# A change to a kernel

A Trainium2 kernel in Tile. Each change is traced through the code before it is run; then its result is given, and at the end why.

## The inputs

From the reference program:

~~~python
D_MODEL = 1024
BATCH = 1
SEQ = 512
DEPTH = 1
ATTN_GROUPS = ((128, 1), (512, 4), (2048, 16))
N_ATTN_GROUPS = 3
HEADS_PER_GROUP = 8
HEAD_DIM_A = 64
ATTN_GROUP_WIDTH = HEADS_PER_GROUP * HEAD_DIM_A
ATTN_QKV_WIDTH = N_ATTN_GROUPS * ATTN_GROUP_WIDTH
DN_HEADS = 8
DN_HEAD_DIM = 128
DN_WIDTH = DN_HEADS * DN_HEAD_DIM
CONV_WIDTH = 4
CHUNK = 64
N_EXPERT_GROUPS = 4
EXPERTS_PER_GROUP = 4
N_EXPERTS = N_EXPERT_GROUPS * EXPERTS_PER_GROUP
TOP_K = 2
D_EXPERT = 256
PLE_DIM = 256
EPS = 1e-6
IN_WIDTHS = (3 * ATTN_QKV_WIDTH, 3 * DN_WIDTH, DN_WIDTH, DN_HEADS, DN_HEADS, D_MODEL, D_MODEL)
IN_TOTAL = 3 * ATTN_QKV_WIDTH + 4 * DN_WIDTH + 2 * DN_HEADS + 2 * D_MODEL
DEPTH_2 = 2
LN_EPS = 1e-5
CONV_WIDTH_2 = 512
CONV_K = 31
N_HEADS = 8
QK_NOPE_DIM = 64
QK_ROPE_DIM = 32
V_HEAD_DIM = 64
Q_LORA_RANK = 256
KV_LORA_RANK = 128
ROPE_BASE = 10000.0
Q_BLOCK = 128
ATTN_WIDTH = N_HEADS * V_HEAD_DIM
IN_EVEN = 2 * CONV_WIDTH_2 + Q_LORA_RANK + KV_LORA_RANK + QK_ROPE_DIM
def setup_inputs(seed=0):
    out = dict(first_inputs(seed))
    for name, value in second_inputs(seed + 1).items():
        if name != "x":
            out[name + "_2"] = value
    return out
def setup_inputs(seed=0):
    import zlib
    import numpy as np
    out = dict(_drawn_inputs(seed))
    spreads = {}
    factors = {'b_router_group': 8.0, 'l1_mix_norm_2': 2.808, 'l1_a_re_2': 6.339}
    for name, (base, spread) in spreads.items():
        noise = np.random.default_rng([zlib.crc32(name.encode()), seed]).standard_normal(out[name].shape)
        drawn = base * np.exp(spread * noise) if base else spread * noise
        out[name] = __import__('jax').numpy.asarray(drawn.astype(out[name].dtype))
    for name, factor in factors.items():
        out[name] = (out[name] * factor).astype(out[name].dtype)
    return out
~~~

## The kernel

This version passes the check below. Parts that the changes do not touch are left out, as marked.

~~~python
from contextlib import ExitStack
import numpy as np
import concourse.bass as bass
import concourse.tile as tile
from concourse import mybir
import concourse._compat as _compat
def _quiet(msg, *args, **kwargs):
    pass
_compat.warn_once_per_call_stack = _quiet
_compat.log.warn_once_per_call_stack = _quiet
try:
    bass.log.warn_once_per_call_stack = _quiet
# ... lines 13 to 19 left out
OP = mybir.AluOpType
AX = mybir.AxisListType
PSUM = bass.MemoryType.PSUM
P = 128
S = 512
D = 1024
KD = D // P
NEG = -1.0e30
MAGIC = float(0x5F3759DF)
# ... lines 29 to 36 stand in the diff
LATE = 15
def _cols(w, idx=None):
    w = np.asarray(w)
    if idx is not None:
        w = w[:, idx]
    k, m = w.shape
    return np.ascontiguousarray(
        w.reshape(k // P, P, m // P, P).transpose(2, 1, 0, 3).reshape(m // P, P, k)
# ... lines 45 to 82 left out
def _param_list(g):
    out = []
    def add(name, a):
        out.append((name, np.ascontiguousarray(a)))
# ... lines 87 to 104 left out
    add("l0_qn", _vec(g("l0_q_norm_2")))
    add("l0_kvn", _vec(g("l0_kv_norm_2")))
# ... lines 107 to 120 left out
def pack(inp):
# ... lines 122 to 163 left out
    rope = np.ones((P, S), np.float32)
    rope[64:80] = rope[80:96] = np.cos(ang)
    rope[96:112], rope[112:128] = -np.sin(ang), np.sin(ang)
    a["rope"] = rope
# ... lines 168 to 178 left out
class Kern:
    def __init__(self, ctx, tc, ins, out, poff, dbg=None):
        self.ctx, self.tc, self.nc, self.I, self.O = ctx, tc, tc.nc, ins, out
# ... lines 182 to 189 left out
    def pool(self, name, bufs, space=None, side=None):
# ... lines 191 to 197 left out
    def V(self, name, i=0, n=1):
        o = self.poff[name]
        return self.par[:, o + i : o + i + n]
    def rsqrt(self, pool, v, n, tag):
        nc = self.nc
        a = pool.tile([P, n], F32, tag=tag + "a", name=tag + "a")
        y = pool.tile([P, n], F32, tag=tag + "y", name=tag + "y")
        nc.vector.tensor_scalar(a.bitcast(I32), v.bitcast(I32), 1, None, op0=OP.arith_shift_right)
        nc.vector.tensor_scalar(y.bitcast(I32), a.bitcast(I32), -1.0, MAGIC, op0=OP.mult, op1=OP.add)
        for _ in range(3):
            nc.vector.tensor_mul(a, y, y)
            nc.vector.scalar_tensor_tensor(a, a, -0.5, v, op0=OP.mult, op1=OP.mult)
            nc.vector.scalar_tensor_tensor(y, a, 1.5, y, op0=OP.add, op1=OP.mult)
        return y
    def rows(self, ps, cols, first=True, rep=P):
        nc = self.nc
        for b, c in enumerate(cols):
# ... lines 215 to 218 left out
    def wslab(self, src, cols, pool_lo=False, raw=None):
        nc = self.nc
        if raw is None:
            raw = self.wp.tile([P, cols], F32, tag="wraw", name="wraw", **self.raw_bufs)
            nc.sync.dma_start(raw, src)
        hi = self.wp.tile([P, cols], F32R, tag="whi", name="whi")
        lo = self.wp.tile([P, cols], F32R, tag="wlo", name="wlo")
        nc.scalar.copy(hi, raw)
# ... lines 227 to 231 left out
    def gemm(self, ps, hi, lo, ah, al, kt, first=True, last=True, m=P):
# ... lines 233 to 239 left out
    def split(self, src, hi, lo, scale=1.0):
        nc = self.nc
        if isinstance(scale, float) and scale == 1.0:
            nc.scalar.copy(hi, src)
            nc.vector.tensor_sub(lo, src, hi.bitcast(F32))
        else:
            nc.scalar.activation(hi, src, AF.Copy, scale=scale)
            nc.vector.scalar_tensor_tensor(lo, src, scale, hi.bitcast(F32), op0=OP.mult, op1=OP.subtract)
# ... lines 248 to 251 left out
        ps = self.pm.tile([P, S], F32, tag="mm", name="mm")
        self.gemm(ps, hi, lo, self.xh, self.xl, KD)
        return ps
    def norm_in(self, gain, w=None, ms=()):
        for k in range(KD):
            self.norm_step(k, gain)
        self.lead = [self.xgemm(w, m) for m in ms]
        self.norm_end()
    def norm_step(self, k, gain):
        nc = self.nc
        self.split(self.x[k], self.xh[k], self.xl[k], self.V(gain, k))
        self.square_step(k)
    def norm_end(self):
        nc = self.nc
        r = self.rsqrt(self.sm, self.mean_square(1.0 / D), 4, "nr")
        self.rcol = r
        ps = self.pa.tile([P, S], F32, tag=self.ptag, name="rbp")
        self.rows(ps, [self.bcast(r[:, t : t + 1]) for t in range(4)])
        nc.scalar.copy(self.rb, ps)
    def square_step(self, k):
        nc = self.nc
        if k == 0:
            self.acc = self.sm.tile([P, S], F32, tag="acc", name="acc", bufs=1)
        self.sq = self.acc if k == 0 else self.sm.tile([P, S], F32, tag="sq", name="sq", bufs=2)
        nc.scalar.activation(self.sq, self.x[k], AF.Square)
        if 0 < k < KD - 1:
            (nc.gpsimd if self.pool_acc else nc.vector).tensor_add(self.acc, self.acc, self.sq)
    def mean_square(self, scale):
        nc = self.nc
        st = self.pa.tile([P, 4], F32, tag=self.ptag, name="st")
        self.tok_stat(st, (self.acc, self.sq))
        v = self.sm.tile([P, 4], F32, tag="nv", name="nv", bufs=2)
        nc.vector.tensor_scalar(v, st, scale, 1e-6, op0=OP.mult, op1=OP.add)
        return v
    def setup(self):
# ... lines 287 to 295 left out
        self.rb = cp.tile([P, S], F32, name="rb")
# ... lines 297 to 302 left out
                self.raw0 = self.wp.tile([P, D], F32, tag="wraw", name="wraw")
# ... lines 304 to 308 left out
        nc.scalar.activation(warm, self.ones[:, 0:1], AF.Square)
        self.idb = cp.tile([P, P], BF, name="idb")
        nc.vector.tensor_copy(self.idb, self.ident)
    def few_cols(self, wh, wl, n, ps=None):
        nc = self.nc
        if ps is None:
            ps = self.pm.tile([n, S], F32, tag="mm", name="mm")
            self.gemm(ps, wh, wl, self.xh, self.xl, KD, m=n)
        r = self.sm.tile([32, S], F32, tag="sq", name="fc", bufs=2)
        nc.scalar.copy(r[:n], ps)
# ... lines 319 to 322 left out
    def dn_scalars(self):
# ... lines 324 to 328 left out
        self.split(wba, wh, wl)
        ps = self.few_cols(wh, wl, 16)
# ... lines 331 to 335 left out
        th = t("bth")
        nc.scalar.activation(th, t1[:, :, 0:8], AF.Tanh, scale=0.5)
        nc.vector.tensor_scalar(self.beta, th, 0.5, 0.5, op0=OP.mult, op1=OP.add)
# ... lines 339 to 341 left out
        nc.scalar.activation(e, ab, AF.Exp, scale=-1.0)
# ... lines 343 to 367 left out
        self.be = t("be")
# ... lines 369 to 375 left out
    def dn_head(self, h):
        nc, dl, pa = self.nc, self.dl, self.pa
# ... lines 378 to 386 left out
        for j in range(3):
            ps = self.xgemm("w_dn", 3 * h + j)
            cin = self.cin
            nc.vector.tensor_mul(cin[:, 4:], ps, self.rb)
            y = T("cy")
            w = lambda i: self.V("conv_w", i * 24 + j * 8 + h)
            nc.scalar.activation(y, cin[:, 4 : 4 + S], AF.Copy, scale=w(3))
            for i in (2, 1, 0):
                nc.vector.scalar_tensor_tensor(y, cin[:, 1 + i : 1 + i + S], w(i), y, op0=OP.mult, op1=OP.add)
            th = T("cth")
            nc.scalar.activation(th, y, AF.Tanh, scale=0.5)
            o = T("s" + "qkv"[j])
            nc.vector.scalar_tensor_tensor(o, th, 1.0, y, op0=OP.add, op1=OP.mult)
            s.append(o)
# ... lines 401 to 409 left out
        q2 = T("cth")
        nc.scalar.activation(q2, pk, AF.Square)
        nc.vector.tensor_reduce(v[:, 4:8], c4(q2), axis=AX.X, op=OP.add)
        q2 = T("cth")
# ... lines 414 to 420 left out
        rq, rk = r[:, 0:4], r[:, 4:8]
# ... lines 422 to 432 left out
        kb, qd = self.sm.tile([P, S], F32, tag="acc", name="kb", bufs=1), T("qd")
# ... lines 434 to 451 left out
        at, aq = T("at"), T("aq")
# ... lines 453 to 460 left out
        x = self.sm.tile([P, S], F32, tag="sq", name="sub", bufs=2)
# ... lines 462 to 499 left out
        ps = ptile("pcps")
# ... lines 501 to 505 left out
        ps = ptile("pcps")
# ... lines 507 to 528 left out
                S1 = dl.tile([P, P], F32, tag="S", name="S", bufs=3)
# ... lines 530 to 544 left out
        q2 = T("xm")
# ... lines 546 to 548 left out
        nc.vector.tensor_reduce(v, c4(tokmajor(q2)), axis=AX.X, op=OP.add)
# ... lines 550 to 555 left out
        ps = ptile("orps")
# ... lines 557 to 559 left out
        ps = self.pm.tile([P, S], F32, tag="mm", name="mm")
        self.gemm(ps, hi, lo, self.xh, self.xl, KD)
        z, th = T("cy"), T("cth")
        nc.vector.tensor_mul(z, ps, self.rb)
        nc.scalar.activation(th, z, AF.Tanh, scale=0.5)
        nc.vector.scalar_tensor_tensor(z, th, 1.0, z, op0=OP.add, op1=OP.mult)
# ... lines 566 to 577 left out
        ps = self.pa.tile([P, S], F32, tag="aa", name="hrow", bufs=2)
# ... lines 579 to 581 left out
    def attention(self):
        for j in range(4):
            for g in range(3):
                yield from self.attn_pair(g, j)
            yield from self.attn_mix(j)
    def attn_pair(self, g, j):
        nc, at, pa = self.nc, self.at, self.pa
# ... lines 589 to 592 left out
        for i in range(3):
            hi, lo = self.wslab(self.I["w_qkv"][12 * g + 3 * j + i], D)
            ps = self.pm.tile([P, S], F32, tag="mm", name="mm")
# ... lines 596 to 607 left out
            q2 = at.tile([P, S], F32, tag="q2", name="q2")
            nc.scalar.activation(q2, x, AF.Square)
            st = ptile("qst")
# ... lines 611 to 618 left out
        ps = self.half_rows(at, r[:, 8:16])
        kn = at.tile([P, S], F32, tag="q2", name="kn")
        nc.vector.scalar_tensor_tensor(kn, k, self.gqk, ps, op0=OP.mult, op1=OP.mult)
        rq = at.tile([P, 4, 2], F32, tag="rq", name="rq")
# ... lines 623 to 626 left out
        for e in range(2):
            hs = slice(e * 64, e * 64 + 64)
# ... lines 629 to 676 left out
        for e, units, pt in jobs:
            hs = slice(e * 64, e * 64 + 64)
# ... lines 679 to 686 left out
    def attn_mix(self, j):
        nc, at, pa = self.nc, self.at, self.pa
        ms = [self.stat[0]]
# ... lines 690 to 702 left out
        mm = at.tile([P, 4, 2], F32, tag="mm_", name="mm_")
# ... lines 704 to 730 left out
    def branch(self):
        nc = self.nc
        for m in range(8):
            th = []
            for i in range(2):
                hi, lo = self.wslab(self.I["w_g"][2 * m + i], D)
                ps = self.pm.tile([P, S], F32, tag="mm", name="mm")
# ... lines 738 to 743 left out
            pA = self.pa.tile([P, S], F32, tag="aux", name="pA")
            self.gemm(pA, hi, lo, self.oah, self.oal, 4)
            hi, lo = self.wslab(self.I["w_brb"][m], D)
            pB = self.pa.tile([P, S], F32, tag="aux", name="pB")
# ... lines 748 to 758 left out
            ps = self.pm.tile([P, S], F32, tag="mm", name="mm")
# ... lines 760 to 772 left out
    def weave(self, *streams):
        for _ in self.interleave(*streams):
            pass
# ... lines 776 to 790 left out
                ps = self.pm.tile([P, S], F32, tag="mm", name="mm")
# ... lines 792 to 820 left out
                z = self.sm.tile([P, S], F32, tag="sq", name="zsq")
# ... lines 822 to 864 left out
    def moe(self, mixer):
# ... lines 866 to 899 left out
        pr = self.pa.tile([20, S], F32, tag="aux", name="prt")
# ... lines 901 to 923 left out
            ps = pool.tile([P, S], F32, tag=tag, name="mm")
# ... lines 925 to 935 left out
        for k in range(KD):
            ps = self.pa.tile([P, S], F32, tag="aux", name="yps")
# ... lines 938 to 941 left out
    def load_raw(self):
        if self.nraw < len(self.esrc):
# ... lines 944 to 946 left out
            raw = pool.tile([P, 1024], F32, tag=tag, name="wraw", **kw)
            self.nc.sync.dma_start(raw, self.esrc[self.nraw])
            self.raws.append(raw)
            self.nraw += 1
    def eslab(self, pool_lo=False):
# ... lines 952 to 956 left out
            hi = self.wp.tile([P, 1024], F32R, tag="whi", name="whi")
# ... lines 958 to 960 left out
        nc.scalar.copy(hi, raw)
# ... lines 962 to 966 left out
    def row_to_dram(self, k, ew, big, h2d):
# ... lines 968 to 970 left out
        ps = self.pa.tile([P, 4, P], F32, tag="aux", name="h2p")
        for b in range(4):
            nc.tensor.transpose(ps[:, b, :], xg[:, b * P : (b + 1) * P], self.ident)
        nc.scalar.copy(big[:, :, k * P : (k + 1) * P], ps)
# ... lines 975 to 977 left out
    def route(self, mp, pr, tri, onb, io, it):
        nc = self.nc
        ps = self.few_cols(None, None, 20, pr)
# ... lines 981 to 984 left out
        V = nc.vector
# ... lines 986 to 1011 left out
        pp = self.pa.tile([P, 4, 16], F32, tag="aux", name="posps")
# ... lines 1013 to 1023 left out
        V.tensor_reduce(pg, ge, axis=AX.X, op=OP.add)
        V.reciprocal(pg, pg)
        V.tensor_scalar(w1, e2, 1.0, None, op0=OP.add)
        V.reciprocal(w1, w1)
        pw = t("pw", 4)
        V.tensor_tensor(pw, ohg, bc(pg, 4), op=OP.mult)
        V.tensor_tensor(pw, pw, w1.rearrange("p (b g) -> p b g", g=5)[:, :, 1:], op=OP.mult)
        V.tensor_tensor(s2, o2, bc(e2, 4), op=OP.mult)
# ... lines 1032 to 1040 left out
        V.tensor_tensor(ct, co, bc(r2, 16), op=OP.mult)
# ... lines 1042 to 1048 left out
        V.scalar_tensor_tensor(posm, pp, 1.0, ec, op0=OP.add, op1=OP.mult)
        def places():
# ... lines 1051 to 1053 left out
            for i, o in enumerate((o1, o2)):
# ... lines 1055 to 1062 left out
    def experts(self, mp, ew, rp, big, route, h2d, ysd):
        nc, V = self.nc, self.nc.vector
# ... lines 1065 to 1067 left out
        def gather(e):
            sel = ew.tile([P, 4, N], BF, tag="sel", name="sel", bufs=1)
            V.tensor_tensor(sel, io[:, None, 1 : 1 + N].to_broadcast([P, 4, N]), posm[:, :, e : e + 1].to_broadcast([P, 4, N]), op=OP.is_equal)
            ps = pw = self.pa.tile([P, 8], F32, tag="aux", name="lps")
            if e < 2:
                pw = self.pa.tile([P, 8], F32, tag="aux", name="lpw")
# ... lines 1074 to 1087 left out
        x, a, at = self.expert_in(ew, g[0][0]), None, None
        for e in range(17):
            if e < 14:
                g.append(gather(e + 2))
# ... lines 1092 to 1094 left out
                ph = self.pm.tile([P, S], F32, tag="mm", name="mm")
# ... lines 1096 to 1109 left out
            if e - 1 < LATE:
                nc.scalar.copy(yo[:, 0:S], ps[0][0:N])
                nc.vector.tensor_copy(yo[:, S:], ps[1][0:N])
                nc.sync.dma_start(yv[0:N, e - 1, :], yo)
            else:
# ... lines 1115 to 1119 left out
                for j in range(2):
                    c = slice(j * S, (j + 1) * S)
                    self.split(ps[j][0:N], yh[0:N, c], yl[0:N, c])
                late.append((yh, yl, oh))
            if e == LATE:
                for b in range(4):
                    ys = []
                    for i in range(2):
# ... lines 1128 to 1130 left out
                        ys.append(y)
                    yt.append(ys)
        return late, yt
    def overflow(self, mp, h2d, pos, ec, co, onb):
        nc, V = self.nc, self.nc.vector
        pc = self.pa.tile([P, 16], F32, tag="aux", name="cntps")
# ... lines 1137 to 1139 left out
        V.tensor_reduce(mx, pc, axis=AX.X, op=OP.max)
        fl = mp.tile([P, 1], I32, name="ovf")
        V.tensor_scalar(fl, mx, float(CAP), None, op0=OP.is_gt)
        past = mp.tile([P, 4, 16], F32, name="past")
        V.tensor_scalar(past, pos, float(CAP), None, op0=OP.is_ge)
        V.tensor_mul(co, co, past)
        flag = nc.values_load(fl[0:1, 0:1], min_val=0, max_val=1)
        with self.tc.If(flag > 0):
            with self.pool("ov", 1) as op_:
                for k in range(KD):
# ... lines 1150 to 1152 left out
                    ps = self.pa.tile([P, S], F32, tag="aux", name="ovx")
                    for b in range(4):
                        nc.tensor.transpose(ps[:, b * P : (b + 1) * P], rows[:, b, k % 4 * P : (k % 4 + 1) * P], self.ident)
                    self.split(ps, self.xh[k], self.xl[k])
                own, self.wp = self.wp, op_
                for e in range(16):
                    cr = op_.tile([P, S], F32, tag="cr", name="cr")
                    nc.scalar.mul(cr, self.row_of(co[:, :, e]), 0.5)
                    V.tensor_mul(cr, cr, self.rb)
                    ah, al = [], []
                    for f in range(2):
                        pgu = [self.pm.tile([P, S], F32, tag="mm", name="mm") for _ in range(2)]
# ... lines 1165 to 1174 left out
                        V.tensor_mul(a, pgu[0], self.rb)
                        nc.scalar.activation(b, a, AF.Tanh, scale=0.5)
# ... lines 1177 to 1179 left out
                        ah.append(op_.tile([P, S], F32R, tag=f"oh{f}", name="oh"))
                        al.append(op_.tile([P, S], F32R, tag=f"ol{f}", name="ol"))
                        self.split(a, ah[f], al[f])
                    w0, l0 = self.wslab(self.I["w_ed"][e, 0], 1024)
                    r1 = op_.tile([P, D], F32, tag="r1", name="r1")
                    nc.sync.dma_start(r1, self.I["w_ed"][e, 1])
                    w1, l1 = op_.tile([P, D], F32R, tag="w1", name="w1_"), op_.tile([P, D], F32R, tag="l1", name="l1_")
                    self.split(r1, w1, l1)
                    for m in range(8):
                        ps = self.pm.tile([P, S], F32, tag="mm", name="mm")
                        c = slice(m * P, (m + 1) * P)
                        self.gemm(ps, w0[:, c], l0[:, c], ah[0:1], al[0:1], 1, last=False)
                        self.gemm(ps, w1[:, c], l1[:, c], ah[1:2], al[1:2], 1, first=False)
                        V.tensor_add(self.x[m], self.x[m], ps)
                self.wp = own
    def expert_in(self, ew, xe):
        nc, N = self.nc, CAP
        xth, xtl = (ew.tile([P, D], F32R, tag=t, name=t) for t in ("xth", "xtl"))
        for i in range(2):
            ps = self.pa.tile([P, 4 * N], F32, tag="aux", name="xeps")
# ... lines 1200 to 1202 left out
            self.split(ps, xth[:, c], xtl[:, c])
# ... lines 1204 to 1214 left out
    def expert_act(self, ew, ph, hw):
        nc, N = self.nc, CAP
        a = ew.tile([P, 256], F32, tag="ea", name="ea")
        nc.scalar.activation(a[0:N], ph[0:N, 0:256], AF.Tanh, scale=hw[0:N, 0:1])
# ... lines 1219 to 1221 left out
    def expert_mid(self, ew, a):
        nc, N = self.nc, CAP
        pt = self.pa.tile([P, 2 * N], F32, tag="aux", name="eat")
# ... lines 1225 to 1228 left out
        self.split(pt, ah, al)
# ... lines 1230 to 1232 left out
        ps = [self.pm.tile([P, S], F32, tag="mm", name="mm") for _ in range(2)]
# ... lines 1234 to 1241 left out
    def ple_in(self):
        nc, pp = self.nc, self.pp
        self.pe, ph, pl = [], [], []
        for k in range(2):
            r = self.sm.tile([P, S], F32, tag="sq", name="praw")
            nc.sync.dma_start(r, self.I["pT"][k])
            ph.append(pp.tile([P, S], F32R, name=f"ph{k}", bufs=1))
            pl.append(pp.tile([P, S], F32R, name=f"pl{k}", bufs=1))
            self.split(r, ph[k], pl[k])
        for m in range(8):
# ... lines 1252 to 1254 left out
            ps = self.pm.tile([P, S], F32, tag="mm", name="mm")
            self.gemm(ps, hi[:, c], lo[:, c], ph, pl, 2)
            t = pp.tile([P, S], F32, name=f"pe{m}", bufs=1)
            nc.scalar.copy(t, ps)
            self.pe.append(t)
# ... lines 1260 to 1263 left out
    def ple(self):
# ... lines 1265 to 1267 left out
        for m in range(8):
            ps = self.xgemm("w_pleg", m)
            t = pp.tile([P, S], F32, tag="t", name="t")
            nc.vector.tensor_mul(t, ps, self.rb)
            nc.scalar.activation(t, t, AF.Tanh, scale=0.5)
# ... lines 1273 to 1288 left out
    def tok_stat(self, ps, tiles, first=True, ncol=1):
        nc = self.nc
        for i, x in enumerate(tiles):
# ... lines 1292 to 1294 left out
    def row_of(self, cols):
        ps = self.pa.tile([P, S], F32, tag="aux", name="rowof")
        self.rows(ps, [self.bcast(cols[:, t : t + 1]) for t in range(4)])
        return ps
    def layer0(self):
        nc = self.nc
        self.norm_in("l0_norm", "w_l0", LEAD)
        self.lo_pool = False
        with ExitStack() as cx:
            self.ch, self.cl = self.xh, self.xl
# ... lines 1305 to 1351 stand in the diff
                    k1 = lp.tile([P, 8, S], F32, name="k1")
                    ps = proj(11)
# ... lines 1354 to 1365 stand in the diff
                        ps = self.pm.tile([P, S], F32, tag="mm", name="mm")
                        hi, lo = wk[1]
                        t = slice(b * P, (b + 1) * P)
                        nc.tensor.matmul(ps, kh[0][:, t], hi, start=True, stop=False)
# ... lines 1370 to 1382 stand in the diff
                        nc.vector.tensor_mul(q1[:, h, :], ps, mq)
                        yield 2.4
                    scale = 96 ** -0.5
                    mlo = lp.tile([P, P], BF, name="mlo")
                    mf = lp.tile([P, P], F32, name="mlof")
                    nc.sync.dma_start(mf, self.I["consts"][:, _COFF["m_lo"][0] : _COFF["m_lo"][0] + P])
                    nc.gpsimd.tensor_copy(mlo, mf)
                    def attend(hp):
                        ot = lp.tile([P, 4, 2, 64], F32, tag="ot", name="ot0", bufs=2)
                        for b in range(4):
# ... lines 1393 to 1396 left out
                            for es in ([[0, 1]] if b < 2 else [[0], [1]]):
                                n = len(es)
                                psc = self.pm.tile([P, n, S // n], F32, tag="mm", name="psc0")
                                for i, e in enumerate(es):
                                    h = 2 * hp + e
                                    nc.tensor.matmul(psc[:, i, :w], q1[:, h, b * P : w], k1[:, h, 0:w], start=i == 0, stop=False, skip_group_check=True)
# ... lines 1403 to 1406 left out
                                nc.vector.tensor_scalar(m, m, -scale, None, op0=OP.mult)
                                pe = lp.tile([P, n, S // n], F32, tag="pe", name="pe0", bufs=3)
                                ppt = self.pa.tile([P, n, S // n], F32, tag="aux", name="ppt0")
                                pt = lp.tile([P, n, S // n], F32, tag="pt", name="pt0", bufs=4)
                                for i, e in enumerate(es):
                                    nc.scalar.activation(pe[:, i, :w], psc[:, i, :w], AF.Exp, bias=mx[:, e : e + 1], scale=scale, accum_out=den[:, e : e + 1])
# ... lines 1413 to 1415 left out
                                nc.scalar.copy(pt[:, :, :w], ppt[:, :, :w])
                            nc.vector.reciprocal(den, den)
                            po = self.pa.tile([P, 2, 64], F32, tag="aux", name="po0")
# ... lines 1419 to 1424 left out
                        pot = self.pa.tile([P, S], F32, tag="aux", name="pot")
                        for b in range(4):
                            nc.tensor.transpose(pot[:, b * P : (b + 1) * P], ot[:, b].rearrange("p e n -> p (e n)"), self.ident)
                        self.split(pot, self.ch[4 + hp], self.cl[4 + hp])
                        yield 1.0
                    for hp in range(4):
                        yield from attend(hp)
# ... lines 1432 to 1456 stand in the diff
                    self.tok_stat(st, (acc, cb[3]))
                    mu = lp.tile([P, 4], F32, name="mu")
                    nc.vector.tensor_scalar(mu, st, 1.0 / 512, None, op0=OP.mult)
                    pmu = self.row_of(mu)
                    yield 2.0
# ... lines 1462 to 1468 stand in the diff
                                             start=(i == 0 and t == 0), stop=i == 3, skip_group_check=True)
                    v = lp.tile([P, 4], F32, name="lnv")
                    nc.vector.tensor_scalar(v, st, 1.0 / 512, 1e-5, op0=OP.mult, op1=OP.add)
                    yield 4.0
                    prs = self.row_of(self.rsqrt(lp, v, 4, "lnr"))
                    hg = lp.tile([P, 8], F32, name="hg")
                    nc.vector.tensor_scalar(hg[:, 0:4], self.V("l0_ln_g", 0, 4), 0.5, None, op0=OP.mult)
                    nc.vector.tensor_scalar(hg[:, 4:8], self.V("l0_ln_b", 0, 4), 0.5, None, op0=OP.mult)
                    for i in range(4):
                        nc.vector.tensor_mul(cb[i], cb[i], prs)
                        th = lp.tile([P, S], F32, tag="cth", name="cth1", bufs=2)
                        nc.scalar.activation(th, cb[i], AF.Tanh, scale=hg[:, i : i + 1], bias=hg[:, 4 + i : 5 + i])
                        nc.scalar.activation(cb[i], cb[i], AF.Identity, scale=self.V("l0_ln_g", i), bias=self.V("l0_ln_b", i))
# ... lines 1482 to 1488 stand in the diff
        self.norm_in(f"l{i}_ffn_norm", f"w_up{i}", LEAD)
        with self.pool(f"ffn{i}", 1) as fp:
            body = self.ffn_body(fp, i, parts)
            if other is None:
                self.weave((body, 1.0))
            else:
                self.weave((body, 338.0), other)
    def ffn_body(self, fp, i, parts):
# ... lines 1497 to 1502 left out
        for n in parts:
            ah, al = [], []
            for m in range(m0, m0 + n):
                c = []
                for j in range(2):
# ... lines 1508 to 1510 left out
                    nc.vector.tensor_mul(e[:, 2:], ps, self.rb)
                    y = fp.tile([P, S], F32, tag=f"fy{j}", name="fy", bufs=2)
                    w = lambda t: self.V(f"l{i}_fcw", t * 44 + f)
                    nc.scalar.activation(y, e[:, 2:], AF.Identity, scale=w(2), bias=self.V(f"l{i}_fcb", f))
                    for t in (1, 0):
                        nc.vector.scalar_tensor_tensor(y, e[:, t : t + S], w(t), y, op0=OP.mult, op1=OP.add)
                    c.append(y)
# ... lines 1518 to 1520 left out
                ah.append(fp.tile([P, S], F32R, tag="ah", name="ah", bufs=ring))
                al.append(fp.tile([P, S], F32R, tag="al", name="al", bufs=ring))
                self.split(c[0], ah[-1], al[-1])
            w = self.I[f"w_dn{i}"]
            for m in range(8):
                ps = self.pm.tile([P, S], F32, tag="mm", name="mm")
# ... lines 1527 to 1534 left out
    def s5_prep(self, sp, tp):
        nc, V, G = self.nc, self.nc.vector, self.nc.gpsimd
# ... lines 1537 to 1549 left out
        V.tensor_scalar(tn, tn, 12582912.0, None, op0=OP.add)
# ... lines 1551 to 1565 left out
        lr, li = t("lr", 5, 16), t("li", 5, 16)
        V.memset(lr[:, 0, :], 1.0)
        V.memset(li[:, 0, :], 0.0)
        V.tensor_mul(lr[:, 1, :], em, cs[:, 0, :])
# ... lines 1570 to 1579 left out
        for a, b in ((1, 1), (2, 1), (2, 2)):
            cmul(lr[:, a + b], li[:, a + b], lr[:, a], li[:, a], lr[:, b], li[:, b])
# ... lines 1582 to 1589 left out
        V.tensor_scalar(nr, lr[:, 1, :], -1.0, None, op0=OP.add)
# ... lines 1591 to 1615 left out
        for l in range(5):
            L, M = b16(lr[:, l, :]), b16(li[:, l, :])
# ... lines 1618 to 1642 left out
        for q4 in range(4):
            qs = slice(4 * q4, 4 * q4 + 4)
            for i in range(2):
                ps = self.pa.tile([P, S], F32, tag="aux", name="w1ps")
                for q in range(4):
                    nc.tensor.transpose(ps[:, q * P : (q + 1) * P], fl(vb[i], 4 * q4 + q), self.ident)
                nc.scalar.copy(w1[i][:, qs, :].rearrange("p q n -> p (q n)"), ps)
                yield 1.0
            ps = self.pa.tile([32, S], F32, tag="aux", name="gps")
# ... lines 1652 to 1656 left out
            nc.scalar.copy(gs.rearrange("p q n -> p (q n)"), ps)
# ... lines 1658 to 1663 left out
        ct, st = (sp.tile([P, 16, P], F32, tag=f"rot{i}", name=f"rot{i}") for i in range(2))
        out["ct"], out["st"] = ct, st
        G.memset(ct[:, :, 0:1], 1.0)
        G.memset(st[:, :, 0:1], 0.0)
        tt = tp.tile([P, 16, 64], F32, tag="big", name="tt_")
        for m in range(7):
# ... lines 1670 to 1672 left out
            a, b = ct[:, :, 0:n], st[:, :, 0:n]
            oc, os_ = ct[:, :, n : 2 * n], st[:, :, n : 2 * n]
# ... lines 1675 to 1681 left out
    def second_half(self, skip=()):
        with self.pool("sp", 1) as sp:
            self.s5 = {}
            with self.pool("tp", 1) as tp:
                prep = self.s5_prep(sp, tp)
                if "f0" in skip:
                    self.weave((prep, 1.0))
# ... lines 1689 to 1691 left out
            if "l1" not in skip:
                self.layer1()
            self.dump_x("x_l1")
    def layer1(self):
        nc = self.nc
        with ExitStack() as cx:
            w1, wc, w3, ct, st, rho = (self.s5[n] for n in ("w1", "wc", "w3", "ct", "st", "rho"))
# ... lines 1699 to 1701 left out
            with self.pool("s5", 1) as lp:
                ut = lp.tile([P, 16, 4, 32], F32, name="ut")
                pu = [self.pm.tile([P, S], F32, tag="mm", name="mm") if j < 3 else self.pa.tile([P, S], F32, tag="aux", name="pu3") for j in range(4)]
                for kk in range(4):
                    if kk == 2:
                        self.norm_end()
                        ps = self.pa.tile([P, S], F32, tag="aux", name="rc4")
                        for j in range(4):
                            nc.tensor.transpose(ps[:, j * P : (j + 1) * P], self.rb.rearrange("p (k j) -> p j k", j=4)[:, j, :], self.ident)
# ... lines 1711 to 1722 left out
                for j in range(4):
                    nc.scalar.activation(ut[:, :, j, :], pu[j].rearrange("p (q c) -> p q c", q=16), AF.Copy, scale=rc[:, j : j + 1])
                V, G = nc.vector, nc.gpsimd
                def inputs(q4):
                    pt = self.pa.tile([P, S], F32, tag="aux", name="utps")
# ... lines 1728 to 1730 left out
                    nc.scalar.copy(u.rearrange("p q n -> p (q n)"), pt)
                    pb = []
                    for i in range(2):
                        p_ = self.pm.tile([P, S], F32, tag="mm", name="pb")
                        for q in range(4):
                            nc.tensor.matmul(p_[:, q * P : (q + 1) * P], w1[i][:, 4 * q4 + q, :], u[:, q, :], start=True, stop=True)
                        pb.append(p_)
                    return u, pb
                def recur(q4, u, pb):
                    f = lambda a: a[:, 4 * q4 : 4 * q4 + 4, :].rearrange("p q n -> p (q n)")
                    c_, s_ = f(ct), f(st)
                    T = lambda n: lp.tile([P, S], F32, tag=n, name=n, bufs=2)
                    t1, t2, t3, t4 = T("t1"), T("t2"), T("t3"), T("t4")
                    b1 = T("b1")
                    nc.scalar.copy(b1, pb[1])
# ... lines 1746 to 1758 left out
                    for i in range(4):
                        a = lp.tile([P, 4, P], F32, tag=f"x{i}", name=f"x{i}_", bufs=2)
                        G.memset(a[:, :, 0:1], 0.0)
                        x.append(a)
# ... lines 1763 to 1767 left out
                def outputs(q4, u, x):
                    py = self.pa.tile([P, S], F32, tag="aux", name="py")
                    for q in range(4):
# ... lines 1771 to 1774 left out
                        for i, a in enumerate(x):
                            nc.tensor.matmul(o, a[:, q, :], w2(i % 2), start=False, stop=i == 3)
                    ys = lp.tile([P, 4, 4, 32], F32, tag="ys", name="ys", bufs=2)
                    nc.scalar.copy(ys.rearrange("p j q c -> p q j c"), py.rearrange("p (q j c) -> p q j c", q=4, j=4))
                    pt = self.pa.tile([P, S], F32, tag="aux", name="ytps")
# ... lines 1780 to 1784 left out
                    self.split(y, yh[q4], yl[q4])
                u, x = [], []
                for i in range(7):
                    if i < 4:
                        u.append(inputs(i))
                    if 1 <= i < 5:
                        x.append(recur(i - 1, *u[i - 1]))
                    if i >= 2 and i < 6:
                        outputs(i - 2, u[i - 2][0], x[i - 2])
                for m in range(8):
                    z = []
                    for j in range(2):
                        hi, lo = self.wslab(self.I["w_glu"][2 * m + j], 512)
                        ps = self.pm.tile([P, S], F32, tag="mm", name="mm")
                        self.gemm(ps, hi, lo, yh, yl, 4)
                        z.append(ps)
# ... lines 1801 to 1804 left out
    def finish(self):
# ... lines 1806 to 1809 left out
        ps = self.row_of(self.rsqrt(self.sm, v, 4, "nr"))
# ... lines 1811 to 1817 left out
def build(tc, ins, out, poff, dbg=None, skip=()):
    with ExitStack() as ctx:
        k = Kern(ctx, tc, ins, out, poff, dbg)
        k.setup()
        steps = [("mix", k.first_mixer), ("ple", lambda: k.moe_ple(skip)), ("l0", k.layer0),
                 ("l1", lambda: k.second_half(skip)), ("f1", lambda: k.ffn(1, (22,)))]
        for n, f in steps:
            if n not in skip or n == "l1" and "f0" not in skip or n == "ple" and "moe" not in skip:
# ... lines 1826 to 1828 left out
            if n not in ("mix", "l1", "ple"):
# ... lines 1830 to 1853 left out
~~~

## The check

Each version is built for the chip and then run in the instruction-level simulator with its race detector on. The run must end, and the outputs must be finite and agree with the reference within bounds. A version can fail by a data race, a semaphore race, a deadlock, NaN or inf, wrong values, a read of memory that it has not written, or a refusal by the build. The simulator fills memory that was never written with NaN and refuses most reads of bytes that still belong to an earlier tile. Tile gives a tile its slot at its first write; tiles of one tag take their slots in the order in which the code first writes them, while other ready work may be reordered; a deadlock over slots is found when the kernel is built.

## Change 1, to the kernel above

~~~diff
--- before.py
+++ after.py
@@ -29,8 +29,8 @@
 DN_T, AT_T = 280.0, 276.0
 DN2 = "cy", "at", "aq", "qd", "kbe", "ktl", "bv"
 S5_T = 150.0
-L0_POOL = 12, 12, 13, 13
-L0_T = 50.0
+L0_POOL = 14
+L0_T = 142.0, 72.0
 LEAD = (0, 1)
 N0, SK = 8, 2
 CAP = 96
@@ -1305,47 +1305,48 @@
             with self.pool("l0", 1) as lp:
                 def proj(m):
                     return self.xgemm("w_l0", m)
-                def latent(ms, gain):
-                    n = len(ms)
-                    hs, ls, sq = [], [], []
-                    for i, m in enumerate(ms):
-                        ps = proj(m)
-                        c = lp.tile([P, S], F32, tag="lat", name="lat", bufs=2)
-                        nc.vector.tensor_mul(c, ps, self.rb)
-                        q2 = lp.tile([P, S], F32, tag="lsq", name="lsq", bufs=2)
-                        nc.scalar.activation(q2, c, AF.Square)
-                        sq.append(q2)
-                        h = lp.tile([P, S], F32R, name=f"lh{m}")
-                        l = lp.tile([P, S], F32R, name=f"ll{m}")
-                        self.split(c, h, l, self.V(gain, i))
-                        hs.append(h)
-                        ls.append(l)
+                def latent(m, gain, i):
+                    ps = proj(m)
+                    c = lp.tile([P, S], F32, tag="lat", name="lat", bufs=2)
+                    nc.vector.tensor_mul(c, ps, self.rb)
+                    q2 = lp.tile([P, S], F32, tag="lsq", name="lsq", bufs=2)
+                    nc.scalar.activation(q2, c, AF.Square)
+                    h = lp.tile([P, S], F32R, name=f"lh{m}")
+                    l = lp.tile([P, S], F32R, name=f"ll{m}")
+                    self.split(c, h, l, self.V(gain, i))
+                    return h, l, q2
+                def latent_rms(sq, tag):
                     st = self.pa.tile([P, 4], F32, tag="aux", name="lst0")
                     self.tok_stat(st, sq)
                     v = lp.tile([P, 4], F32, tag="lv", name="lv0", bufs=2)
-                    nc.vector.tensor_scalar(v, st, 1.0 / (n * P), 1e-6, op0=OP.mult, op1=OP.add)
-                    return hs, ls, self.rsqrt(lp, v, 4, f"lr{ms[0]}")
+                    nc.vector.tensor_scalar(v, st, 1.0 / (len(sq) * P), 1e-6, op0=OP.mult, op1=OP.add)
+                    return self.rsqrt(lp, v, 4, tag)
                 ca = []
-                for i in range(4):
-                    pa_ = proj(2 * i)
-                    c = lp.tile([P, 30 + S], F32, name=f"ca{i}")
-                    nc.gpsimd.memset(c[:, 0:30], 0.0)
-                    nc.vector.tensor_mul(c[:, 30:], pa_, self.rb)
-                    pg_ = proj(2 * i + 1)
-                    th = lp.tile([P, S], F32, tag="cth", name="cth0", bufs=2)
-                    nc.vector.tensor_mul(th, pg_, self.rb)
-                    nc.scalar.activation(th, th, AF.Tanh, scale=0.5)
-                    nc.vector.scalar_tensor_tensor(c[:, 30:], th, 1.0, c[:, 30:], op0=OP.add, op1=OP.mult)
-                    ca.append(c)
                 def attention():
-                    qh, ql, rq = latent([8, 9], "l0_qn")
-                    yield 10.0
-                    kh, kl, rk = latent([10], "l0_kvn")
-                    yield 6.0
+                    for i in range(4):
+                        pa_ = proj(2 * i)
+                        c = lp.tile([P, 30 + S], F32, name=f"ca{i}")
+                        nc.gpsimd.memset(c[:, 0:30], 0.0)
+                        nc.vector.tensor_mul(c[:, 30:], pa_, self.rb)
+                        yield 5.5
+                        pg_ = proj(2 * i + 1)
+                        th = lp.tile([P, S], F32, tag="cth", name="cth0", bufs=2)
+                        nc.vector.tensor_mul(th, pg_, self.rb)
+                        nc.scalar.activation(th, th, AF.Tanh, scale=0.5)
+                        nc.vector.scalar_tensor_tensor(c[:, 30:], th, 1.0, c[:, 30:], op0=OP.add, op1=OP.mult)
+                        ca.append(c)
+                        yield 5.5
                     rope = lp.tile([P, S], F32, name="rope")
                     nc.sync.dma_start(rope, self.I["rope"])
-                    mq = lp.tile([P, S], F32, name="mq")
-                    nc.vector.tensor_mul(mq, rope, self.row_of(rq))
+                    *hl, sk_ = latent(10, "l0_kvn", 0)
+                    kh, kl = ([a] for a in hl)
+                    yield 5.5
+                    h0, l0, sq0 = latent(8, "l0_qn", 0)
+                    yield 5.0
+                    rk = latent_rms([sk_], "lr10")
+                    h1, l1, sq1 = latent(9, "l0_qn", 1)
+                    qh, ql = [h0, h1], [l0, l1]
+                    yield 5.5
                     mk = lp.tile([64, S], F32, name="mk")
                     nc.scalar.copy(mk, self.row_of(rk)[0:64])
                     q1 = lp.tile([P, 8, S], F32, name="q1")
@@ -1354,12 +1355,12 @@
                     kr = lp.tile([P, S], F32, tag="lat", name="kr", bufs=2)
                     nc.vector.tensor_mul(kr[64:], ps[64:], self.rb[64:])
                     nc.vector.tensor_mul(kr[64:], kr[64:], rope[64:])
+                    yield 5.5
+                    rq = latent_rms([sq0, sq1], "lr8")
                     both = lp.tile([P, 64], F32, name="both")
                     for i in range(2):
                         for j in range(2):
                             nc.vector.tensor_copy(both[64 + 32 * i : 96 + 32 * i, 32 * j : 32 * j + 32], self.ident[64 + 32 * i : 96 + 32 * i, 64 + 32 * i : 96 + 32 * i])
-                    pr = self.pa.tile([P, S], F32, tag="aux", name="krps")
-                    nc.tensor.matmul(pr[64:], both[64:], kr[64:], start=True, stop=True)
                     wk = [self.wslab(self.I["w_uk"], 1024), self.wslab(self.I["w_uv"], 512)]
                     v1 = lp.tile([P, 4, S], F32, name="v1")
                     for b in range(4):
@@ -1370,13 +1371,20 @@
                         nc.tensor.matmul(ps, kh[0][:, t], lo, start=False, stop=False)
                         nc.tensor.matmul(ps, kl[0][:, t], hi, start=False, stop=True)
                         nc.scalar.activation(v1[:, b, :], ps, AF.Copy, scale=rk[:, b : b + 1])
-                    yield 8.0
+                        yield 0.7
+                    pr = self.pa.tile([P, S], F32, tag="aux", name="krps")
+                    nc.tensor.matmul(pr[64:], both[64:], kr[64:], start=True, stop=True)
+                    nc.vector.tensor_copy(k1[64:, 0, :], pr[64:])
+                    for h in range(1, 8):
+                        nc.scalar.copy(k1[64:, h, :], pr[64:])
+                    mq = lp.tile([P, S], F32, name="mq")
+                    nc.vector.tensor_mul(mq, rope, self.row_of(rq))
+                    yield 2.4
                     for h in range(8):
                         ps = self.pm.tile([P, S], F32, tag="mm", name="mm")
                         hi, lo = wk[0]
                         self.gemm(ps, hi[:, h * P : (h + 1) * P], lo[:, h * P : (h + 1) * P], kh, kl, 1)
                         nc.vector.tensor_mul(k1[0:64, h, :], ps[0:64], mk)
-                        nc.scalar.copy(k1[64:, h, :], pr[64:])
                         hi, lo = self.wslab(self.I["w_uq"][h], 256)
                         ps = self.pm.tile([P, S], F32, tag="mm", name="mm")
                         self.gemm(ps, hi, lo, qh, ql, 2)
@@ -1432,25 +1440,28 @@
                 def conv():
                     cb = []
                     for i in range(4):
+                        while len(ca) <= i:
+                            yield 0.5
                         u = ca[i]
                         y, y2 = lp.tile([P, S], F32, name=f"cv{i}"), lp.tile([P, S], F32, tag="y2", name="y2", bufs=2)
                         w = lambda j, i=i: self.V("l0_conv_w", j * 4 + i)
-                        nc.scalar.activation(y, u[:, 30:], AF.Copy, scale=w(30))
-                        nc.gpsimd.tensor_scalar(y2, u[:, 0:S], w(0), 0.0, op0=OP.mult, op1=OP.add)
-                        n = L0_POOL[i]
-                        for j in range(1, 30):
-                            if j < n:
+                        yp = self.pa.tile([P, S], F32, tag="aux", name="cvps")
+                        nc.scalar.activation(yp, u[:, 30:], AF.Copy, scale=w(30))
+                        nc.scalar.activation(y2, u[:, 0:S], AF.Copy, scale=w(0))
+                        n = L0_POOL
+                        for j in range(n, 30):
+                            if 1 <= j - n + 1 < n:
                                 z = lp.tile([P, S], F32, tag="tap", name="tap", bufs=2)
-                                nc.gpsimd.tensor_scalar(z, u[:, j : j + S], w(j), 0.0, op0=OP.mult, op1=OP.add)
+                                j_ = j - n + 1
+                                nc.scalar.activation(z, u[:, j_ : j_ + S], AF.Copy, scale=w(j_))
                                 nc.gpsimd.tensor_add(y2, y2, z)
-                            else:
-                                nc.vector.scalar_tensor_tensor(y, u[:, j : j + S], w(j), y, op0=OP.mult, op1=OP.add)
-                                yield 0.7
-                        nc.vector.tensor_add(y, y, y2)
+                            nc.vector.scalar_tensor_tensor(yp, u[:, j : j + S], w(j), yp, op0=OP.mult, op1=OP.add)
+                            yield 0.7
+                        nc.vector.tensor_add(y, yp, y2)
                         nc.scalar.activation(y, y, AF.Identity, scale=0.5, bias=self.V("l0_conv_b", i))
                         cb.append(y)
                         yield 0.7
-                    acc = lp.tile([P, S], F32, tag="lsq", name="acc", bufs=2)
+                    acc = lp.tile([P, S], F32, tag="csq", name="acc", bufs=2)
                     nc.vector.tensor_add(acc, cb[0], cb[1])
                     nc.vector.tensor_add(acc, acc, cb[2])
                     st = self.pa.tile([P, 4], F32, tag="aux", name="lnst")
@@ -1462,7 +1473,7 @@
                     st = self.pa.tile([P, 4], F32, tag="aux", name="lnst2")
                     for i in range(4):
                         nc.vector.tensor_sub(cb[i], cb[i], pmu)
-                        q2 = lp.tile([P, S], F32, tag="lsq", name="lsq2", bufs=2)
+                        q2 = lp.tile([P, S], F32, tag="csq", name="lsq2", bufs=2)
                         nc.scalar.activation(q2, cb[i], AF.Square)
                         for t in range(4):
                             nc.tensor.matmul(st[:, t : t + 1], q2[:, t * P : (t + 1) * P], self.ones[:, 0:1],
@@ -1482,7 +1493,7 @@
                         nc.vector.scalar_tensor_tensor(cb[i], th, 1.0, cb[i], op0=OP.add, op1=OP.mult)
                         self.split(cb[i], self.ch[i], self.cl[i], 0.5)
                         yield 2.0
-                self.weave((attention(), 100.0), (conv(), L0_T))
+                self.weave((attention(), L0_T[0]), (conv(), L0_T[1]))
             self.residual("w_l0oa", self.ch[4:], self.cl[4:], 4)
             self.residual("w_l0oc", self.ch[:4], self.cl[:4], 4)
     def ffn(self, i, parts, other=None):
~~~

### Trace

1. The diff, hunk by hunk.
- Constants: `L0_POOL` becomes 14 and `L0_T` a pair of weave weights.
- `latent` splits into `latent` and `latent_rms`. The `ca` loop moves into `attention()`. The order becomes latent 10, 8, `rk`, 9, and `mq` moves later. Tags `lat`, `lsq` (bufs=2), `cth`, `lv`, and PSUM `aux`, `mm` are touched.
- `rq = latent_rms([sq0, sq1], "lr8")` moves after `kr`, and `pr` ("krps", `aux`) is removed there.
- `pr` is now made after the `v1` loop. The eight copies to `k1[64:, h, :]` and `mq` follow at once.
- `conv`: polls on `ca`, accumulates in a new PSUM tile `yp` (`aux`), and moves tap scaling from GpSimd to ScalarE. `acc` gets tag `csq`.
- `lsq2` gets tag `csq`.
- `weave` takes `L0_T[0]`, `L0_T[1]`.

2. Are all 31 taps still summed once? With n = 14, j runs 14..29.
- j = 14 gives j_ = 1, j = 20 gives j_ = 7, and j = 26 gives j_ = 13.
- For j = 27..29, `j - n + 1` is 14..16, which fails `< n`, so no side tap is made.
- `y2` holds tap 0 plus taps 1..13. `yp` holds tap 30 (`u[:, 30:]`, width 512) plus taps 14..29.
- The count is 14 + 17 = 31, and `tensor_add(y, yp, y2)` is the first write of `y`. The largest slice is `u[:, 29:541]` in a tile of width 542.

3. Are the `yp` operands legal?
- ScalarE writes fp32 to PSUM with `activation(yp, ...)`.
- `scalar_tensor_tensor(yp, u, w(j), yp)` has one tensor input from PSUM, one from SBUF, and an SBUF pointer scalar, all from partition 0. The Trainium skill, "PSUM — Partial Sum Buffer", allows VectorE at most one PSUM tensor input and 4-byte writes; both hold.
- `tensor_add(y, yp, y2)` likewise reads one PSUM input.
- GpSimd touches only `y2` and `z`, both SBUF.
- No matmul targets `yp`, so the written-bits play no part.

4. Does `conv` read `ca[i]` before it is complete? `ca.append(c)` stands after the final `scalar_tensor_tensor(c[:, 30:], th, 1.0, ...)`, and `while len(ca) <= i: yield 0.5` holds `conv` back until then. The `yield 5.5` in mid-trip comes before the append, so a half-built `c` is never visible. Columns 0:30 come from the `memset`. The body of `interleave` is left out. A generator that yields time lets the other stream advance under any weighted weave.

5. Do two `lsq` slots serve three squares? The write order is `sk_`, `sq0`, `sq1`.
- `sk_` takes slot A and `sq0` takes slot B.
- `rk = latent_rms([sk_], "lr10")` is traced before `latent(9, ...)`, so the only reader of `sk_`, the `tok_stat` matmuls, needs nothing from `sq1`.
- `sq1` then takes slot A.
- `sq0` and `sq1` stay live until `latent_rms([sq0, sq1], "lr8")`. In that span `conv` no longer uses `lsq`, because `acc` and `lsq2` are both `csq`.
- Two live tiles sit in two slots.

6. `lat` and `cth`. Each `c` is consumed by its own Square and `split` inside `latent`, and `kr` is the fourth `lat` tile. Its reader, the `pr` matmul, comes later, but no `lat` tile is written in between. `cth0` and `cth1` share a tag; `cth1` needs all four `cb`, hence all four `ca`, so every `cth0` is done first.

7. Values in the reordered latents. `len(sq) * P` is 128 for `rk` and 256 for `rq`, matching the ranks 128 and 256. The gain indices are 0 for `l0_kvn` and 0, 1 for `l0_qn`, as before. `kh, kl = ([a] for a in hl)` gives `[h]`, `[l]`. `xgemm` is left out. With `LEAD = (0, 1)`, `proj(0)` and `proj(1)` are still the first two calls.

8. Moved reads.
- `rope` is loaded before `kr[64:]` and `mq` read it.
- `rq` is defined before `row_of(rq)`, and `mq` is written before the head loop reads it.
- `both[64:]` is filled before the `pr` matmul.
- `k1[64:, 0, :]` comes from VectorE and h = 1..7 from ScalarE, so all eight heads are written.
- Those two engines read the same bank and quadrants of `pr`. The Trainium skill, "PSUM — Partial Sum Buffer", warns that two readers collide, but both go through one pool tile, and Tile serializes same-bank pairs of two engines within a tensor.

9. Can `yp` exhaust `aux`? It holds one slot over 16 yields. The `bufs` of `self.pa` for this phase is left out, so the bound comes from the passing code.
- There `pr` was written before the `v1` loop and read through the head loop, across `yield 8.0` and the `yield 2.4` steps.
- In `conv`, `pmu` lives across `yield 2.0` and is read for i = 1..3 after `lnst2` is first written at i = 0. So `pmu` and `lnst2` are live together in code order.
- After the change, each attention `aux` tile before `attend` has all its readers traced before the next yield: `row_of(rk)`, `lst0`, `pr`, `row_of(rq)`.
- Each is also released without needing the next one; `row_of(rq)` is not an input to the `pr` copies.
- The demand beside `yp` is therefore one slot at a time.

10. Within `conv`, `yp` of trip i ends at `tensor_add(y, yp, y2)`, before `yp` of trip i+1 is written, and the last one ends before `lnst`. The peak of `conv` stays at two (`pmu`, `lnst2`). In `attend`, `ppt` is released by `nc.scalar.copy(pt, ppt)`, and `pot` by `split`. The lines with one of its yields and the readers of `po` are left out. The release of `yp` depends only on `ca`, `par` and the `tap` and `y2` rings, none of which depends on a later attention tile. The printed lines show no attention `aux` tile that blocks with every other slot held across a yield.

11. `csq` ring. `acc` is read by `tok_stat(st, (acc, cb[3]))` before any `lsq2`. Each `lsq2` is read by its four matmuls. The `tap` ring behaves the same: ScalarE writes `z`, GpSimd adds it, and the slot is freed.

12. Space. The tag `csq` adds 2 × 2048 = 4096 bytes per partition to pool `l0`, and nothing else grows in SBUF. The total cannot be formed from the printed lines. `yp` is [128, 512] fp32, one bank, the same size as the other `aux` tiles.

13. Weighing. Taps, operand rules, first writes and the `lsq` ring all close on printed lines, and no fault is certain. Two risks rest on unseen lines: a slot deadlock on `aux` with `yp` live, and 4 KiB more SBUF. The riskiest new access is the long-lived `yp`. It is closed by `nc.vector.tensor_add(y, yp, y2)` together with the moved `pr` copies, which stop attention from holding an `aux` slot through the head loop. The forecast is that the version passes.

Verdict before the run: it passes the check (chance of passing: 72 in 100).

### Result

The version passed the check. It also gave the right result on a Trainium2 chip.

## Why change 1 passed

A near version deadlocked:

~~~text
DeadlockException: Deadlock detected!
Tile acc_15671 (needed by I-15672, InstTensorTensor from kernel.py::1465) is waiting for a slot of tag 'lsq' of pool 'l0' (bufs=2); all of that tag's slots are held by lsq_15501, lsq_15585.
Tile mm_15899 (needed by I-15900, InstMatmult from kernel.py::238) is waiting for a slot of tag 'mm' (without tag= or offset=, a tile's tag is its name) of pool 'pmm' (bufs=3); all of that tag's slots are held by mm_15811, mm_15858, mm_15884.
[cut]
~~~

From that version to this one:

~~~diff
--- before.py
+++ after.py
@@ -31,5 +31,5 @@
 S5_T = 150.0
 L0_POOL = 14
-L0_T = 125.0, 100.0
+L0_T = 142.0, 72.0
 LEAD = (0, 1)
 N0, SK = 8, 2
@@ -1462,5 +1462,5 @@
                         cb.append(y)
                         yield 0.7
-                    acc = lp.tile([P, S], F32, tag="lsq", name="acc", bufs=2)
+                    acc = lp.tile([P, S], F32, tag="csq", name="acc", bufs=2)
                     nc.vector.tensor_add(acc, cb[0], cb[1])
                     nc.vector.tensor_add(acc, acc, cb[2])
@@ -1474,5 +1474,5 @@
                     for i in range(4):
                         nc.vector.tensor_sub(cb[i], cb[i], pmu)
-                        q2 = lp.tile([P, S], F32, tag="lsq", name="lsq2", bufs=2)
+                        q2 = lp.tile([P, S], F32, tag="csq", name="lsq2", bufs=2)
                         nc.scalar.activation(q2, cb[i], AF.Square)
                         for t in range(4):
~~~

The tightest place is the two-slot tag `lsq`. The old `latent` had no `yield` between its Squares and `self.tok_stat(st, sq)`, so `conv` could share the tag safely. Now `sk_` and `sq0` are both live across `yield 5.0`, and `sq0` and `sq1` across two `yield 5.5`, until `latent_rms([sq0, sq1], "lr8")`. A third `lsq` tile traced in either window finds no slot. The lines `tag="csq", name="acc"` and `tag="csq", name="lsq2"` move `conv` off that tag.

The near version kept `tag="lsq"`. Its message shows `acc_15671` waiting on `lsq` (bufs=2), held by `lsq_15501` and `lsq_15585`, likely `sq0` and `sq1`.

The likely cycle follows from Tile's rule that tiles of one tag are first written in code order. The squares are released by matmuls into `lst0`, tag `aux`. `lnst`, also `aux`, is traced straight after `acc` with no `yield`, so it precedes `lst0`, and its first write reads `acc`. The `mm` wait is likely a consequence; the message is cut.

The weights `125.0, 100.0` likely placed `acc` in that window. New weights with the old tag, and old weights with `csq`: not run. By the code, `csq` closes this cycle for any weights.

The trace in hindsight. The forecast was right. Step 5 decided it: it counted two live squares in two slots and noted that `acc` and `lsq2` are both `csq`. Step 2 slips in one detail: the slice that reaches furthest is `u[:, 30:]`, which is 30:542, not 29:541; it still ends inside the width of 542. Step 13 ranked `yp` as the riskiest access, while the near run points at `lsq`, which step 5 had closed. Step 4 guessed at `interleave`, step 7 rested on the left-out `xgemm`, and steps 9 and 10 on the left-out `bufs` of `self.pa` and a left-out yield of `attend`. The pass settles these doubts for these weights: `aux` has room beside `yp`, and the added 4096 bytes per partition fit.

To carry over. When a change puts a `yield` between the write of a tagged tile and its last reader in a woven stream, count the tiles of that tag live across the `yield` against `bufs`. Then check that, where the other stream allocates under that tag while the slots are full, the release of those slots does not depend on the new tile, directly or through another tag's order.
